# A change to a kernel

A Trainium2 kernel in raw Bass. Each change is traced through the code before it is run; then its result is given, and at the end why.

## The inputs

From the reference program:

~~~python
D_MODEL = 1024
BATCH = 1
SEQ = 512
DEPTH = 1
DEC_BATCH = 8
DEC_SEQ = 4
PAST_LEN = 2048
PAGE_SIZE = 128
CONV_W = D_MODEL // 2
CONV_K = 3
HEAD_DIM = 64
N_HEADS = (D_MODEL // 2) // HEAD_DIM
N_KV = 2
GROUP = N_HEADS // N_KV
ATT_W = N_HEADS * HEAD_DIM
KV_W = N_KV * HEAD_DIM
WINDOW = 128
Q_BLOCK = WINDOW
ATT_SCALE = HEAD_DIM ** -0.5
N_BRANCH = 2
IN_W = 3 * CONV_W + ATT_W + 2 * KV_W + N_BRANCH * D_MODEL
N_EXPERTS = 32
TOP_K = 4
D_FF = D_MODEL
SWIGLU_ALPHA = 1.702
SWIGLU_LIMIT = 7.0
MOE_BLOCK = 128
PLE_DIM = 256
RMS_EPS = 1e-5
kernel_name = "hybrid_gated_conv_swa_moe_step"
_drawn_inputs = setup_inputs
def setup_inputs(seed: int = 0) -> dict:
    key = jax.random.key(seed)
    ks = jax.random.split(key, 32)
    f32 = jnp.float32
    wb = min(WINDOW, PAST_LEN)
    nrm = lambda k, shape, s: jax.random.normal(k, shape, f32) * s
    gain = lambda k, shape: 1.0 + 0.01 * jax.random.normal(k, shape, f32)
    return {
        "x_prompt": nrm(ks[0], (BATCH, SEQ, D_MODEL), 1.0),
        "x_sample": nrm(ks[1], (DEC_BATCH, DEC_SEQ, D_MODEL), 1.0),
        "state_conv": nrm(ks[2], (DEPTH, DEC_BATCH, CONV_K - 1, CONV_W), 0.5),
        "cache_k": nrm(ks[3], (DEPTH, DEC_BATCH, wb, N_KV, HEAD_DIM), 1.0),
        "cache_v": nrm(ks[4], (DEPTH, DEC_BATCH, wb, N_KV, HEAD_DIM), 1.0),
        "p_prompt": nrm(ks[5], (DEPTH, BATCH, SEQ, PLE_DIM), 1.0),
        "p_sample": nrm(ks[6], (DEPTH, DEC_BATCH, DEC_SEQ, PLE_DIM), 1.0),
        "g_mix": gain(ks[7], (DEPTH, D_MODEL)),
        "w_in": nrm(ks[8], (DEPTH, D_MODEL, IN_W), D_MODEL ** -0.5),
        "conv_w": nrm(ks[9], (DEPTH, CONV_K, CONV_W), CONV_K ** -0.5),
        "sinks": nrm(ks[10], (DEPTH, N_HEADS), 0.5),
        "w_branch": nrm(ks[11], (DEPTH, N_BRANCH, CONV_W, D_MODEL), CONV_W ** -0.5),
        "w_out": nrm(ks[12], (DEPTH, D_MODEL, D_MODEL), D_MODEL ** -0.5),
        "g_ffn": gain(ks[13], (DEPTH, D_MODEL)),
        "w_router": nrm(ks[14], (DEPTH, D_MODEL, N_EXPERTS), D_MODEL ** -0.5),
        "b_router": nrm(ks[15], (DEPTH, N_EXPERTS), 0.01),
        "w_up": nrm(ks[16], (DEPTH, N_EXPERTS, D_MODEL, 2 * D_FF), D_MODEL ** -0.5),
        "b_up": nrm(ks[17], (DEPTH, N_EXPERTS, 2 * D_FF), 0.01),
        "w_down": nrm(ks[18], (DEPTH, N_EXPERTS, D_FF, D_MODEL), D_FF ** -0.5),
        "b_down": nrm(ks[19], (DEPTH, N_EXPERTS, D_MODEL), 0.01),
        "g_ple": gain(ks[20], (DEPTH, D_MODEL)),
        "w_ple_gate": nrm(ks[21], (DEPTH, D_MODEL, D_MODEL), D_MODEL ** -0.5),
        "w_ple": nrm(ks[22], (DEPTH, PLE_DIM, D_MODEL), PLE_DIM ** -0.5),
        "g_final": gain(ks[23], (D_MODEL,)),
    }
def setup_inputs(seed=0):
    import zlib
    import numpy as np
    out = dict(_drawn_inputs(seed))
    spreads = {}
    factors = {'b_up': 8.0, 'b_down': 8.0, 'g_ple': 200.0, 'g_final': 196.224}
    for name, (base, spread) in spreads.items():
        noise = np.random.default_rng([zlib.crc32(name.encode()), seed]).standard_normal(out[name].shape)
        drawn = base * np.exp(spread * noise) if base else spread * noise
        out[name] = __import__('jax').numpy.asarray(drawn.astype(out[name].dtype))
    for name, factor in factors.items():
        out[name] = (out[name] * factor).astype(out[name].dtype)
    return out
~~~

## The kernel

This version passes the check below. Parts that the changes do not touch are left out, as marked.

~~~python
import math
from contextlib import ExitStack
import numpy as np
import concourse.bass as bass
from concourse import mybir
F32 = mybir.dt.float32
F32R = mybir.dt.float32r
I32 = mybir.dt.int32
U32 = mybir.dt.uint32
ALU = mybir.AluOpType
ACT = mybir.ActivationFunctionType
AX_X = mybir.AxisListType.X
P = 128
D = 1024
KT = D // P
# ... lines 16 to 30 left out
WIN = 128
SCALE = HD ** -0.5
NEXP, TOPK = 32, 4
# ... lines 34 to 46 left out
SETS = 3
CAP = 32 * SETS
LAPS = (T - 1) // CAP
LB = 256
Z_CHUNKS = 9
PAIRS = 4
BR_CHUNKS = 3 * PAIRS
# ... lines 54 to 56 left out
UPC, DNC = 8, 4
BLK = UPC + DNC
PEEL = 3
MAXOVER = (T * TOPK - NEXP) // CAP
# ... lines 61 to 65 left out
TB = tiles_after(Z_CHUNKS + BR_CHUNKS - 1) + NT
# ... lines 67 to 69 left out
def build(nc, A, O):
    with ExitStack() as ctx:
        def sem(name):
            return ctx.enter_context(nc.semaphore(name))
        SB0 = (nc.sbuf_base + 31) // 32 * 32
        nc.alloc_sbuf_tensor("slab", [P, 212800 // 4], F32)
        def at(name, shape, dt, off):
            n = int(np.prod(shape[1:])) * 4
            assert off + n <= 212800, (name, off + n)
            return nc.alloc_sbuf_tensor_at(name, shape, dt, offset=SB0 + off)
        CB = CH * 4
# ... lines 81 to 84 left out
        R0 = 12 * CB
        R1 = R0 + 2 * KT * T * 4
        R2 = R1 + 2 * KT * T * 4
        RC = R2 + 39680
        aTh = at("aTh", [P, KT, T], F32R, R0)
        aTl = at("aTl", [P, KT, T], F32R, R0 + KT * T * 4)
# ... lines 91 to 104 left out
        S = at("S", [P, NH, 256], F32, XA)
# ... lines 106 to 128 left out
        hrow = at("hrow", [P, NT, D], F32, R0)
# ... lines 130 to 136 left out
        gff4 = at("gff4", [P, QD], F32, R0 + 26848)
        off = R0 + 20480
# ... lines 139 to 149 left out
        slot = at("slot", [P, NT * TOPK], F32, off); off += (NT * TOPK * 4 + 31) // 32 * 32
        mask = at("mask", [P, NT, NEXP], F32, off); off += (NT * NEXP * 4 + 31) // 32 * 32
        before = at("before", [P, NT, NEXP], F32, off); off += (NT * NEXP * 4 + 31) // 32 * 32
        all4 = at("all4", [P, 4, NEXP], F32, off); off += (4 * NEXP * 4 + 31) // 32 * 32
        over = at("over", [P, 2], F32, off); off += (32 + 31) // 32 * 32
        pos = at("pos", [P, 2], F32, off); off += (32 + 31) // 32 * 32
        oh16 = at("oh16", [P, 2, MAXOVER], F32, R0 + 34304)
        ohk = at("ohk", [P, 2, MAXOVER], F32, R0 + 34048)
        kov = at("kov", [P, 2], F32, R0 + 34240)
        tabE = at("tabE", [1, 64], I32, off); off += (256 + 31) // 32 * 32
        tabN = at("tabN", [1, 8], I32, off); off += (32 + 31) // 32 * 32
        assert off <= R1
        xT = at("xT", [P, KT, CAP], F32, R1 + 24576)
        xg = at("xg", [P, D], F32, R2 + 13824)
# ... lines 164 to 169 stand in the diff
        rank1 = at("rank1", [P, NT * TOPK, P], F32, R0)
        entry = at("entry", [P, NT * TOPK, 2, NB], F32, R0 + 10240)
        blk = at("blk", [P, NB], F32, R2 + 12416)
        padi = at("padi", [P, NB], F32, R2 + 4864)
        bup = at("bup", [8, 512], F32R, R2 + 5120)
        bsel = at("bsel", [8, SETS, P], F32R, R2 + 35328)
        bself = at("bself", [8, SETS * P], F32, R1 + 16384)
        hot0 = at("hot0", [P, NT, P], F32, R2 + 7168)
        ent0 = at("ent0", [P, NT], F32, R2 + 9728)
        pad0 = at("pad0", [P, 1], F32, R2 + 9760)
# ... lines 180 to 186 left out
        gT3 = at("gT3", [3 * NEXP, T], F32R, R0 + 30944)
# ... lines 188 to 191 left out
        pTh = at("pTh", [P, 2, SEQ], F32R, R0 + 27872)
        pTl = [at("pTl0", [P, SEQ], F32R, R0 + 31968), at("pTl1", [P, SEQ], F32R, R2 + 37152)]
# ... lines 194 to 197 left out
        xnb = at("xnb", [P, 3, D], F32, R0)
        yl = at("yl", [P, D], F32R, R0 + 12288)
        yh = at("yh", [P, D], F32R, R0 + 16384)
        gfin = at("gfin", [P, D], F32, R0 + 20480)
        nS = at("nS", [P, KT, TS], F32, R0 + 24576)
        gple = at("gple", [P, D], F32, R0 + 26848)
        gpl4 = at("gpl4", [P, QD], F32, R0 + 33120)
# ... lines 205 to 207 left out
        gate3 = at("gate3", [P, SETS], F32, R2 + 10144)
# ... lines 209 to 220 left out
        ident = small("ident", [P, P])
# ... lines 222 to 252 left out
        gside = small("gside", [P, SETS, NB + 1])
        assert off <= 212800, off
        ps = nc.alloc_psum_tensor("ps", [P, 8, 512], F32)
        def slot2(s):
            return ps[:, 2 * s:2 * s + 2, :].rearrange("p b n -> p (b n)")
# ... lines 258 to 265 left out
        tiles_done = sem("tiles_done")
# ... lines 267 to 344 left out
        bup_in = sem("bup_in")
        bd_in = sem("bd_in")
        b_one = sem("b_one")
        gsum_done = sem("gsum_done")
        gs_hi = sem("gs_hi")
        gs_lo = sem("gs_lo")
        gs_tr = sem("gs_tr")
        gs_ev = sem("gs_ev")
        bd_mm = sem("bd_mm")
# ... lines 354 to 365 stand in the diff
        yn_done = sem("yn_done")
        scattered = sem("scattered")
        p_in = sem("p_in")
        ple_in = sem("ple_in")
        pl_hi = sem("pl_hi")
        pl_lo = sem("pl_lo")
        pick_in = sem("pick_in")
        picked = sem("picked")
        yh_done = sem("yh_done")
# ... lines 375 to 407 left out
        def _(sp):
            for i in range(NT):
                src = A["x_prompt"][0, P * i:P * i + P] if i < 4 else A["x_sample"].rearrange("n t d -> (n t) d")
                sp.dma_start(xin[0:ROWS[i], i, :], src).then_inc(x_in[i], 16)
                if i == 0:
                    sp.dma_start(gmix[:], A["g_mix"].broadcast_to([P, D])).then_inc(g_in, 16)
                    sp.dma_start(ident[:], A["c_ident"]).then_inc(g_in, 16)
# ... lines 415 to 427 left out
            for src, dst in (("cache_k", "k_sample"), ("cache_v", "v_sample")):
                sp.dma_start(O[dst][0][:, 0:WIN - TDEC].rearrange("n w g d -> n (w g d)"),
# ... lines 430 to 450 left out
            sp.wait_ge(tiles_done, tiles_after(Z_CHUNKS + BR_CHUNKS - 2))
# ... lines 452 to 455 left out
            sp.wait_ge(tiles_done, tiles_after(Z_CHUNKS + BR_CHUNKS - 1))
# ... lines 457 to 476 left out
            for i in range(NT):
# ... lines 478 to 480 left out
                if i == NT - 1:
                    sp.wait_ge(tiles_done, TB)
# ... lines 483 to 504 left out
            for c in range(DNC):
                sp.dma_start(raw[UPC + c][:], w_dn[0, c]).then_inc(landed[UPC + c], 16)
# ... lines 507 to 512 left out
            def body(i, first):
                e_cur, e_prev = expert_of(i), expert_of(i - 1)
                sp.wait_ge(tiles_done, TB + 1 if first else TB + 12 * i - 15)
# ... lines 516 to 518 left out
                for l in range(UPC if first else BLK):
                    sp.wait_ge(tiles_done, TB + l + 1 if first else TB + 12 * i - 16 + l + 1)
                    if l < UPC:
                        src = w_up[bass.ds(e_cur, 1), l].rearrange("e p n -> (e p) n")
                    else:
                        src = w_dn[bass.ds(e_prev, 1), l - UPC].rearrange("e p n -> (e p) n")
                    sp.dma_start(raw[l][:], src).then_inc(landed[l], 16)
            body(1, True)
            body(2, False)
            sp.wait_ge(b_rnd, 2)
            sp.dma_start(gate_r[0][:], A["w_ple_chunks"][1]).then_inc(ple_in, 16)
            sp.wait_ge(tab_done, 1)
            end = sp.value_load(tabN[0:1, 0:1], min_val=NEXP, max_val=NEXP + MAXOVER)
            nb = sp.value_load(tabN[0:1, 1:2], min_val=NEXP - PEEL, max_val=NEXP + MAXOVER - PEEL) + PEEL
            with sp.Fori(PEEL, end) as i:
                body(i, False)
            e_prev = sp.value_load(tabE[0:1, bass.ds(nb - 1, 1)], min_val=0, max_val=NEXP - 1)
# ... lines 536 to 542 stand in the diff
            sp.dma_start(gple[:], A["g_ple"].broadcast_to([P, D])).then_inc(gf_in, 16)
            sp.wait_ge(act_rows, SETS * nb)
            for i in range(2):
                sp.dma_start(hq[i][:], h_dram[P * i:P * i + P]).then_inc(x_in[i], 16)
            for g in (2, 3, 4):
                sp.dma_start(gate_r[g - 1][:], A["w_ple_chunks"][g]).then_inc(landed[g + 2], 16)
            sp.wait_ge(xh_done, nb + 1)
            for i in range(2, NT - 1):
                sp.dma_start(hq[i][:], h_dram[P * i:P * i + P]).then_inc(x_in[i], 16)
            for j in range(4):
# ... lines 553 to 560 left out
            for i in range(NT - 1):
                dst = O["y_prompt"][0, P * i:P * i + P]
                for hf in range(2):
                    cols = slice(512 * hf, 512 * hf + 512)
                    sp.wait_ge(o_done, 2 * i + hf + 1)
                    sp.dma_start(dst[:, cols], hq[i][:, cols]).then_inc(out_done, 16)
            sp.wait_ge(o_done, 9)
            dst = O["y_sample"].rearrange("n t d -> (n t) d")
            for j in (0, 1):
                sp.dma_start(dst[:, QD * j:QD * j + QD], hq[4][TS * j:TS * j + TS]).then_inc(out_done, 16)
# ... lines 571 to 574 left out
        def _(pool):
# ... lines 576 to 580 left out
            def rows_from(index):
                nc.gpsimd.indirect_dma_start(xg[0:CAP], None, m_dram, bass.IndirectOffsetOnAxis(ap=index, axis=0),
                                             bounds_check=T - 1, oob_is_err=False).then_inc(gathered, 16)
# ... lines 584 to 588 left out
                nc.gpsimd.indirect_dma_start(h_dram, bass.IndirectOffsetOnAxis(ap=index, axis=0), yrow[0:CAP], None,
                                             bounds_check=T - 1, oob_is_err=False, compute_op=ALU.add).then_inc(scattered, 16)
            def scatter(i):
                pool.wait_ge(y_done, i + 1)
                pool.wait_ge(y_side, i + 1)
                nc.gpsimd.tensor_copy(ius[:], rowi[:, bass.ds(i, 1)]).then_inc(pool_set, 1)
                pool.drain()
                rows_to(ius[0:CAP, 0:1])
            pool.wait_ge(rows_out[1], 32)
            pool.wait_ge(rows_out[0], 96)
# ... lines 599 to 619 stand in the diff
            pool.wait_ge(scattered, 16 * nb - 32)
            scatter(nb - 2)
            pool.wait_ge(scattered, 16 * nb - 16)
        @block.scalar
        def _(act):
            def round_chunk(s, slot, land):
                act.wait_ge(landed[s], land)
                nc.scalar.activation(wh[slot][:], raw[s][:], ACT.Copy).then_inc(rounded, 1)
            def round_mix(c):
                if c >= SPL_MIX:
                    act.wait_ge(tiles_done, tiles_after(c - SPL_MIX))
                round_chunk(c % RAW_MIX, c % SPL_MIX, 16 * mix_uses(c))
            def round_wo(g):
                c = Z_CHUNKS + BR_CHUNKS + g
                if g == 0:
                    act.wait_ge(tiles_done, tiles_after(c - SPL_MIX))
                elif g == 1:
                    act.wait_ge(conv_out, 32)
                elif g == 2:
                    act.wait_ge(tiles_done, tiles_after(c - SPL_MIX - 1))
# ... lines 640 to 643 left out
            def x_stat(i):
# ... lines 645 to 648 left out
                nc.scalar.activation(slot2(3)[0:r, :], xin[0:r, i, :], ACT.Square, accum_out=ss[0:r, i:i + 1])\
# ... lines 650 to 653 left out
            def x_high(i):
                act.wait_ge(tr_done, i + 1)
                r = ROWS[i]
                nc.scalar.activation(aTh[:, :, P * i:P * i + r],
                                     slot2(X_SLOT[i])[:, 0:KT * r].rearrange("p (k n) -> p k n", k=KT), ACT.Copy)\
# ... lines 659 to 673 left out
            def z_copy(n):
                act.wait_ge(tiles_done, n + 1)
                src = slot2(n % 2).rearrange("p (b n) -> p b n", b=2)[:, :, 0:HALF]
# ... lines 677 to 689 left out
            def exps(n):
                lo = WIN if n == 0 else 0
                act.wait_ge(at_dv, 6 * n + 5)
                for h in range(NH):
                    nc.scalar.activation(S[:, h, lo:], S[:, h, lo:], ACT.Exp, bias=negm[:, h:h + 1], scale=SCALE,
                                         accum_out=den[:, h:h + 1])
                nc.scalar.activation(es[:], esi[:], ACT.Exp).then_inc(at_ex, 1)
            def probs(n):
                act.wait_ge(at_tr, n + 1)
                lo = 1 if n == 0 else 0
                nc.scalar.activation(PT[:, 0:8, :].rearrange("p (h k) q -> p h k q", k=2)[:, :, lo:, :],
                                     ps[:, 4:6, :].rearrange("p b (h k q) -> p (b h) k q", k=2, q=P)[:, :, lo:, :],
# ... lines 702 to 766 left out
            for dp in range(PAIRS):
                c = Z_CHUNKS + 3 * dp
                for r in range(2):
                    for u in range(2):
                        act.wait_ge(tiles_done, tiles_after(c + r - 1) + u + 1)
# ... lines 772 to 776 left out
                        src = slot2(2 * r + u).rearrange("p (b n) -> p b n", b=2)[:, :, 0:HALF]
# ... lines 778 to 798 left out
            def p_high():
                act.wait_ge(tr_done, NT + 1)
                nc.scalar.activation(pS[:], ps[:, 4, 0:2 * TS].rearrange("p (k t) -> p k t", k=2), ACT.Copy)
                nc.scalar.activation(pTh[:].rearrange("p k n -> p (k n)"), slot2(3), ACT.Copy).then_inc(th_done, 1)
# ... lines 803 to 813 left out
            def m_copy(i):
# ... lines 815 to 817 left out
                if i < NT - 1:
                    nc.scalar.activation(hTf[:, i % 2, :], slot2(2), ACT.Copy).then_inc(mtr_ev, 1)
                else:
                    nc.scalar.activation(hTf[:, i % 2, 0:KT * TS].rearrange("p (j b t) -> p b j t", b=2, t=TS),
                                         slot2(2)[:, 0:KT * TS].rearrange("p (b j t) -> p b j t", b=2, t=TS), ACT.Copy)\
# ... lines 823 to 826 left out
                    p_high()
                m_copy(i)
            act.wait_ge(folded, 1)
            nc.scalar.activation(std[:, 4:5], ps[:, 0, 300:301], ACT.Sqrt, scale=1.0 / D, bias=epsb[:, 0:1]).then_inc(std_done, 1)
            def pp_copy(n):
                i = PP_ORDER[n]
                act.wait_ge(pp_mm, n + 1)
                src = ps[:, PP_BANK[n]:PP_BANK[n] + 2, :].rearrange("p b n -> p (b n)")
                nc.scalar.activation(pp[:, i, 0:WF[i]], src[:, 0:WF[i]], ACT.Copy).then_inc(pp_ev, 1)
# ... lines 836 to 858 stand in the diff
                                     scale=gcol[0:CAP, bass.ds(b, 1)]).then_inc(y_done, 1)
            pp_copy(1)
            act.wait_ge(io_in, 32)
# ... lines 862 to 880 stand in the diff
            end = act.value_load(tabN[0:1, 0:1], min_val=NEXP, max_val=NEXP + MAXOVER)
            nb = act.value_load(tabN[0:1, 1:2], min_val=NEXP - PEEL, max_val=NEXP + MAXOVER - PEEL) + PEEL
            with act.Fori(PEEL, end) as i:
                body(i, False)
            def round_ple(g):
                if g == 1:
                    act.wait_ge(ple_in, 32)
                    act.wait_ge(pp_mm, NT)
                else:
                    act.wait_ge(landed[g + 2], 16 * nb + 16)
                nc.scalar.activation(gate_h[g - 1][:], gate_r[g - 1][:], ACT.Copy).then_inc(rounded, 1)
            round_ple(1)
            act.wait_ge(gsum_done, 1)
            nc.scalar.activation(gs3[:, :, 0:NEXP], gsum[:], ACT.Copy)
            nc.scalar.activation(gs3[:, :, NEXP:2 * NEXP], gsum[:], ACT.Copy).then_inc(gs_hi, 1)
            act.wait_ge(scattered, 16 * nb - 32)
            y_copy(nb - 2, TB + 12 * nb - 4)
# ... lines 898 to 904 stand in the diff
            nc.scalar.activation(yh[0:CAP, 0:2 * LB].rearrange("p (b n) -> p b n", b=2), ps[0:CAP, 3:5, 0:LB], ACT.Copy,
                                 scale=gate1[0:CAP, 0:1]).then_inc(yh_done, 1)
            nc.scalar.activation(yh[0:CAP, 2 * LB:3 * LB], ps[0:CAP, 5, 0:LB], ACT.Copy, scale=gate1[0:CAP, 0:1]).then_inc(yh_done, 1)
            act.wait_ge(yn_done, 1)
            nc.scalar.activation(yh[0:CAP, 3 * LB:], yn[0:CAP], ACT.Copy).then_inc(yh_done, 1)
            round_ple(2)
            def in_square(i):
                w = WF[i]
                act.wait_ge(h_add, i + 1)
# ... lines 914 to 937 left out
            def n_high(i):
# ... lines 939 to 945 left out
                if i < NT - 1:
                    nc.scalar.activation(nTh[:, i % 2].rearrange("p k n -> p (k n)"), slot2(2), ACT.Copy).then_inc(nhi, 1)
                else:
                    nc.scalar.activation(nS[:].rearrange("p (j b) t -> p b j t", b=2),
                                         slot2(2)[:, 0:KT * TS].rearrange("p (b j t) -> p b j t", b=2, t=TS), ACT.Copy).then_inc(nhi, 1)
# ... lines 951 to 960 left out
            for i in range(NT):
                act.wait_ge(rinv_in, i + 1)
                for hf in range(2 if i < NT - 1 else 1):
                    act.wait_ge(g_mm, 2 * i + hf + 1)
                    cols = slice(512 * hf, 512 * hf + (512 if i < NT - 1 else QD))
                    nc.scalar.activation(xnb[:, i % 3, cols], slot2(GATE_SLOT[i])[:, cols], ACT.Sigmoid,
# ... lines 967 to 986 left out
        def _(dve):
            def split(cnt, s, slot):
                dve.wait_ge(rounded, cnt)
                nc.vector.tensor_tensor(wl[slot][:], raw[s][:], wh[slot][:].bitcast(F32), ALU.subtract)\
# ... lines 991 to 1005 left out
            def x_low(i):
                dve.wait_ge(th_done, i + 1)
                tok = slice(P * i, P * i + ROWS[i])
                nc.vector.tensor_tensor(aTl[:, :, tok], slot2(X_SLOT[i])[:, 0:KT * ROWS[i]].rearrange("p (k n) -> p k n", k=KT),
# ... lines 1010 to 1028 left out
            def soft_a(n):
                lo = WIN if n == 0 else 0
# ... lines 1031 to 1035 left out
                for h in range(NH):
                    ins = nc.vector.scalar_tensor_tensor(
                        out=S[:, h, lo:], in0=negd[:, lo:], scalar=SLOPE[h] / SCALE,
                        in1=ps[:, 4 + h // 2, 256 * (h % 2) + lo:256 * (h % 2) + 256], op0=ALU.mult, op1=ALU.add)
                ins.then_inc(at_dv, 1)
                dve.wait_ge(at_dv, 6 * n + 1)
                nc.vector.tensor_reduce(mx[:], S[:, :, lo:], AX_X, ALU.max).then_inc(at_dv, 1)
# ... lines 1043 to 1048 left out
            def soft_b(n):
                lo = WIN if n == 0 else 0
# ... lines 1051 to 1057 left out
                for h in range(NH):
                    ins = nc.vector.tensor_scalar(S[:, h, lo:], S[:, h, lo:], rden[:, h:h + 1], None, ALU.mult)
                ins.then_inc(at_dv, 1)
            def probs(n):
                dve.wait_ge(at_tr, n + 1)
                lo = 1 if n == 0 else 0
                nc.vector.tensor_copy(PT[:, 8:16, :].rearrange("p (h k) q -> p h k q", k=2)[:, :, lo:, :],
                                      ps[:, 6:8, :].rearrange("p b (h k q) -> p (b h) k q", k=2, q=P)[:, :, lo:, :])\
# ... lines 1066 to 1072 left out
            def z_mult(n):
                dve.wait_ge(tiles_done, n + 1)
                src = slot2(n % 2).rearrange("p (b n) -> p b n", b=2)[:, :, 0:HALF]
# ... lines 1076 to 1112 left out
            def query_low(n):
                dve.wait_ge(zev_act, n + 1)
                src = slot2(n % 2).rearrange("p (b n) -> p b n", b=2)
# ... lines 1116 to 1200 left out
            for dp in range(PAIRS):
# ... lines 1202 to 1208 left out
                for u in range(2):
                    d = 2 * dp + u
                    dve.wait_ge(tiles_done, tiles_after(c + 1) + u + 1)
                    dve.wait_ge(sig_g, 4 * dp + 4)
                    for r in range(2):
                        src = slot2(2 * u + r).rearrange("p (b n) -> p b n", b=2)[:, :, 0:HALF]
# ... lines 1215 to 1237 left out
            def add_out(i):
                w = WF[i]
                dve.wait_ge(tiles_done, TB - NT + i + 1)
                nc.vector.tensor_tensor(hrow[:, i, 0:w], slot2(i % 2)[:, 0:w], hrow[:, i, 0:w], ALU.add).then_inc(wo_ev, 1)
# ... lines 1242 to 1336 left out
            nc.vector.scalar_tensor_tensor(out=slot[:], in0=lap[:], scalar=float(-CAP), in1=rk0[:], op0=ALU.mult, op1=ALU.add)\
# ... lines 1338 to 1361 left out
            def slot_hots(tiles):
                for i in tiles:
                    mine = slice(TOPK * i, TOPK * i + TOPK)
                    nc.vector.tensor_tensor(rank1[:, mine, :], iota[:].unsqueeze(1).broadcast_to([P, TOPK, P]),
                                            slot[:, mine].unsqueeze(2).broadcast_to([P, TOPK, P]), ALU.is_equal).then_inc(rank_hot, 1)
            def slot_table():
# ... lines 1368 to 1376 left out
                for g in range(SETS):
                    nc.vector.tensor_copy(gside[CAP:P, g, 0:NB], gcol[32 * g:32 * g + 32, 0:NB])
            def linear(i):
                for b in range(SETS):
                    dve.wait_ge(silu_done, SETS * i + b + 1)
                    src = ps[:, b, :].rearrange("p (n t) -> p n t", t=2)[:, :, 1]
                    nc.vector.tensor_scalar(gl[:, 1, b, :], src, LIMIT + 1.0, 1.0 - LIMIT, ALU.min, ALU.max).then_inc(lin_done, 1)
            def swiglu(i):
                for b in range(SETS):
                    dve.wait_ge(lin_done, SETS * i + b + 1)
                    nc.vector.scalar_tensor_tensor(out=arow[:, LB * b:LB * b + LB], in0=gl[:, 0, b, :], scalar=SILU_MAX, in1=gl[:, 1, b, :],
                                                   op0=ALU.min, op1=ALU.mult).then_inc(act_rows, 1)
            def side_rows(b, chunk_done):
                dve.wait_ge(tiles_done, chunk_done)
                for g in range(SETS):
# ... lines 1392 to 1400 stand in the diff
            swiglu(0)
            def body(i, first):
                if not first:
# ... lines 1404 to 1410 stand in the diff
            end = dve.value_load(tabN[0:1, 0:1], min_val=NEXP, max_val=NEXP + MAXOVER)
            nb = dve.value_load(tabN[0:1, 1:2], min_val=NEXP - PEEL, max_val=NEXP + MAXOVER - PEEL) + PEEL
            with dve.Fori(PEEL, end) as i:
                body(i, False)
            nc.vector.tensor_tensor(gpr[:], oneh[:], ev[:].rearrange("p i k -> p (i k)").unsqueeze(2).broadcast_to([P, NT * TOPK, NEXP]),
                                    ALU.mult).then_inc(r_step, 1)
            dve.wait_ge(r_step, b + 20)
            nc.vector.tensor_reduce(gsum[:], gpr[:].rearrange("p (i k) e -> p i e k", k=TOPK), AX_X, ALU.add).then_inc(gsum_done, 1)
            def split_ple(g):
# ... lines 1420 to 1425 stand in the diff
            dve.wait_ge(scattered, 16 * nb - 32)
            side_rows(nb - 2, TB + 12 * nb - 4)
            dve.wait_ge(pick_in, 1)
            for i in range(NT):
                r = ROWS[i]
                ins = nc.vector.tensor_scalar(Sel[:, P * i:P * i + r], iota[:, 0:r], float(P * i), idxf[:, 0:1], ALU.add, ALU.is_equal)
            ins.then_inc(picked, 1)
            dve.wait_ge(tiles_done, TB + 12 * nb)
            for g in range(SETS):
                ins = nc.vector.tensor_scalar(yn[32 * g:32 * g + 32, :], ps[CAP:P, 3 + g, 0:LB], gate3[CAP:P, g:g + 1], None, ALU.mult)
            ins.then_inc(yn_done, 1)
            dve.wait_ge(scattered, 16 * nb - 16)
# ... lines 1438 to 1447 left out
            def h_rows(i):
# ... lines 1449 to 1461 left out
                nc.vector.tensor_tensor(hq[i][:], slot2(BIAS_SLOT[i])[:, 0:w], hq[i][:], ALU.add).then_inc(h_add, 1)
# ... lines 1463 to 1470 left out
            def n_low(i):
# ... lines 1472 to 1481 left out
                nc.vector.tensor_tensor(nTl[:, i % 2].rearrange(flat), slot2(2), nTh[:, i % 2].bitcast(F32).rearrange(flat),
# ... lines 1483 to 1531 left out
        def _(pe):
# ... lines 1533 to 1538 left out
            def x_turn(i):
# ... lines 1540 to 1543 left out
                for k in range(KT):
                    ins = nc.tensor.transpose(slot2(X_SLOT[i])[:, r * k:r * k + r], xin[0:r, i, P * k:P * k + P], ident[0:r, 0:r])
# ... lines 1546 to 1563 left out
            first_half(0, 1).then_inc(tiles_done, 1)
            first_half(1, 1).then_inc(tiles_done, 1)
            def project(c, slots, tiles=(0, 1), between=()):
# ... lines 1567 to 1570 left out
                for u in tiles:
                    slots(u)
                    out = slot2(slot_of(c, u))
                    for k in range(KT):
                        lh, ll = w_h[:, k, P * u:P * u + P], w_l[:, k, P * u:P * u + P]
                        for w, a in ((lh, aTh), (lh, aTl), (ll, aTh)):
                            for b in range(2):
                                ins = mmul(out[:, 512 * b:512 * b + HALF], w, a[:, k, HALF * b:HALF * b + HALF],
                                           start=(k == 0 and a is aTh and w is lh),
                                           stop=(k == KT - 1 and w is ll), skip_group_check=False)
# ... lines 1581 to 1583 left out
                    ins.then_inc(tiles_done, 1)
# ... lines 1585 to 1600 left out
            def scores(n):
# ... lines 1602 to 1606 left out
                lo = WIN if n == 0 else 0
                for h in (*range(2, NH), 0, 1):
# ... lines 1609 to 1612 left out
                    keys = slice(P * (n - 1) + lo, P * (n + 1))
                    ins = three(ps[:, 4 + h // 2, 256 * (h % 2) + lo:256 * (h % 2) + 256], qTh[half, j, tok],
                                qTl[half, j, tok], kTh[half, keys], kTl[half, keys], True, True)
                ins.then_inc(at_sc, 1)
            def turn(n):
                pe.wait_ge(at_dv, 6 * n + 6)
                lo = 1 if n == 0 else 0
                for h in range(NH):
                    for kt in range(lo, 2):
                        ins = nc.tensor.transpose(ps[:, 4 + h // 2, 256 * (h % 2) + P * kt:256 * (h % 2) + P * kt + P],
                                                  S[:, h, P * kt:P * kt + P], ident[:])
                ins.then_inc(at_tr, 1)
            def values(n):
                lo = 1 if n == 0 else 0
                pe.wait_ge(at_ea, n + 1)
                pe.wait_ge(at_ed, n + 1)
                for g in range(NKV):
                    for j in range(GRP):
                        h = GRP * g + j
                        for kt in range(lo, 2):
                            ins = mmul(ps[HD * g:HD * g + HD, 4, P * j:P * j + P],
                                       vrow[:, n - 1 + kt, HD * g:HD * g + HD], PT[:, 2 * h + kt, :],
                                       start=(kt == lo), stop=(kt == 1))
# ... lines 1636 to 1645 left out
            def sample_turn():
                pe.wait_ge(at_dv, 31)
                for a in range(2):
                    nc.tensor.transpose(ps[:, 5, P * a:P * a + P], Ss[:, a, 0:P], ident[:])
                    ins = nc.tensor.transpose(ps[0:TS, 6, P * a:P * a + P], Ss[:, a, P:160], ident[:])
# ... lines 1651 to 1662 left out
            def conv_rows():
                pe.wait_ge(cst_done, 1)
                for c in range(CT):
                    ins = nc.tensor.transpose(ps[0:18, 4, P * c:P * c + P], cst[:, c, :], ident[:])
                ins.then_inc(cst_tr, 1)
            def sample_back():
                pe.wait_ge(sv_copy, 1)
                for a in range(2):
                    ins = nc.tensor.transpose(ps[:, 5, P * a:P * a + P], Ss[:, a, 0:P], ident[:])
                ins.then_inc(at_pv, 1)
            def new_rows():
# ... lines 1674 to 1676 left out
                for i in range(4):
                    nc.tensor.transpose(ps[:, 4, P * i:P * i + P], kvT[:, 1, P * i:P * i + P], ident[:])
                nc.tensor.transpose(ps[0:TS, 5, 0:P], kvT[:, 1, SEQ:T], ident[:])
                nc.tensor.transpose(ps[:, 5, P:2 * P], kvT[:, 0, SEQ - WIN:SEQ], ident[:])
                nc.tensor.transpose(ps[0:TS, 5, 2 * P:3 * P], kvT[:, 0, SEQ:T], ident[:]).then_inc(pre_pe, 1)
            pe.wait_ge(st_in, 16)
            for c in range(CT):
                ins = nc.tensor.transpose(ps[:, 4, 16 * c:16 * c + 16], strow[:, P * c:P * c + P], ident[0:16, 0:16])
            ins.then_inc(pre_pe, 1)
            pe.wait_ge(ck_in, 16)
            for n in range(NSEQ):
                ins = nc.tensor.transpose(ps[:, 5 + n // 4, P * (n % 4):P * (n % 4) + P], ckrow[:, n, :], ident[:])
# ... lines 1689 to 1718 left out
            for dp in range(PAIRS):
# ... lines 1720 to 1730 left out
                for u in range(2):
                    pe.wait_ge(sig_g, 4 * dp + 2 * (u + 1))
                    for r in range(2):
                        out = slot2(2 * u + r)
                        for k in range(CT):
                            lh, ll = w_h[:, CT * r + k, P * u:P * u + P], w_l[:, CT * r + k, P * u:P * u + P]
                            for w, y in ((lh, yTh), (lh, yTl), (ll, yTh)):
                                for b in range(2):
                                    ins = mmul(out[:, 512 * b:512 * b + HALF], w, y[:, CT * r + k, HALF * b:HALF * b + HALF],
                                               start=(k == 0 and w is lh and y is yTh), stop=(k == CT - 1 and w is ll))
                    ins.then_inc(tiles_done, 1)
            def out_rows(i):
# ... lines 1743 to 1746 left out
                if i == NT - 1:
                    pe.wait_ge(ms_done, KT)
                    for k in range(KT):
                        for part in (wo_h, wo_l):
                            for g in range(WO_CHUNKS):
                                j = WO_COL[g]
                                w = part[g][:].bitcast(F32).rearrange("p (k n) -> p k n", k=KT)
                                ins = mmul(ps[TS * j:TS * j + TS, 0, 0:QD], mS[:, k, :], w[:, k, :],
                                           start=(k == 0 and part is wo_h), stop=(k == KT - 1 and part is wo_l))
                        if k == 2:
                            h_turn(i - 1)
                    ins.then_inc(tiles_done, 1)
# ... lines 1759 to 1765 left out
                for n, (g, k) in enumerate(order):
# ... lines 1767 to 1775 left out
                    ins = three(slot2(i % 2)[0:r, col:col + 256], mTh[:, k, tok], mTl[:, k, tok],
# ... lines 1777 to 1783 left out
                ins.then_inc(tiles_done, 1)
            def p_turn():
                pe.wait_ge(p_in, 32)
                for k in range(2):
                    cols = slice(P * k, P * k + P)
                    nc.tensor.transpose(ps[:, 4, TS * k:TS * k + TS], prow[0:TS, 4, cols], ident[0:TS, 0:TS])
                    for i in range(NT - 1):
                        ins = nc.tensor.transpose(ps[:, 6 + k, P * i:P * i + P], prow[:, i, cols], ident[:])
                ins.then_inc(tr_done, 1)
            def h_turn(i):
# ... lines 1794 to 1798 left out
                for k in range(WF[i] // P):
                    ins = nc.tensor.transpose(slot2(2)[:, P * k:P * k + P], hrow[:, i, P * k:P * k + P], ident[:])
# ... lines 1801 to 1819 left out
            def project_ple(m, halves=(0, 1)):
# ... lines 1821 to 1823 left out
                if i == NT - 1:
                    for k in range(2):
                        for w in (p_h, p_l):
                            for j in range(4):
                                ins = mmul(ps[TS * j:TS * j + TS, PP_BANK[m], 0:QD], pS[:, k, :],
                                           w[:, k, QD * j:QD * j + QD].bitcast(F32),
                                           start=(k == 0 and w is p_h), stop=(k == 1 and w is p_l))
# ... lines 1831 to 1857 left out
                r = ROWS[i]
                ins = mmul(ps[:, 7, 0:1], hot0[0:r, i, :], ent0[0:r, i:i + 1], start=(i == 0), stop=(i == NT - 1))
            ins.then_inc(row0_mm, 1)
            pe.wait_ge(r_step, R0S + ROUT * NT + 1)
            mmul(ps[:, 6, 4:6], tri[:], over[:], start=True, stop=False)
            mmul(ps[:, 6, 5:6], ones[:], over[:, 0:1], start=False, stop=True).then_inc(rk_mm, 1)
            project_ple(2, (1,))
            pe.wait_ge(hot1_done, 1)
            for i in range(NT):
                r = ROWS[i]
# ... lines 1868 to 1884 stand in the diff
                if k == 0:
                    for b in range(SETS):
                        mmul(ps[:, b, :], bsel[:, b, :], bup[:], start=True, stop=False)
                for b in range(SETS):
                    for j, g, q in groups(b):
# ... lines 1890 to 1896 stand in the diff
                            side = 2 * SETS
                            a = acT[:, k, 32 * g:32 * g + 32] if k < side else acT[:, 2 * g + k - side, CAP:P]
                            ins = mmul(ps[32 * j:32 * j + 32, 3 + b, 0:LB], a, raw[slot][:, D * (k % 2) + LB * q:D * (k % 2) + LB * q + LB],
                                       start=(k == 0), stop=(k == KT - 1))
                ins.then_inc(tiles_done, 1)
            pe.wait_ge(r_step, R0S + ROUT * NT + 9)
            for c in range(2):
                mmul(ps[0:1, 3, 0:MAXOVER], code[:, 0:1], oh16[:, c, :], start=(c == 0), stop=(c == 1))
            for c in range(2):
# ... lines 1906 to 1908 left out
            ins.then_inc(rk_mm, 1)
            def slot_rows(tiles):
                for i in tiles:
                    r = ROWS[i]
                    pe.wait_ge(rank_hot, i + 1)
                    for k in range(TOPK):
                        n = TOPK * i + k
                        ins = mmul(ps[:, 4, 0:2 * NB], rank1[0:r, n, :], entry[0:r, n].rearrange("p c b -> p (c b)"),
                                   start=(n == 0), stop=(n == NT * TOPK - 1))
# ... lines 1918 to 1924 stand in the diff
            pe.wait_ge(row1_step, 2)
            for k in range(UPC):
                pe.wait_ge(landed[k], 16 * used[k] + 16)
                if k == 0:
                    pe.wait_ge(b_rnd, 2)
# ... lines 1930 to 1937 stand in the diff
            def body(i, first):
                for l in range(UPC):
                    pe.wait_ge(landed[l], 16 * used[l] + 16 * i + 16)
                    if l == 0:
                        pe.wait_ge(bup_in, 32 * i + 32)
# ... lines 1943 to 1953 stand in the diff
                    pe.wait_ge(y_done, i - 1)
# ... lines 1955 to 1961 stand in the diff
            nb = pe.value_load(tabN[0:1, 1:2], min_val=NEXP - PEEL, max_val=NEXP + MAXOVER - PEEL) + PEEL
            with pe.Fori(PEEL, end) as i:
# ... lines 1964 to 1977 stand in the diff
                        r = ROWS[i]
                        ins = nc.tensor.transpose(slot2(0)[0:3 * NEXP, P * i:P * i + r], gs3[0:r, i, :].bitcast(F32), ident[0:r, 0:r])
                    ins.then_inc(gs_tr, 1)
            def bias_rows(t):
                if t >= 2:
                    pe.wait_ge(h_add, 1 if t == 2 else t)
                if t == NT - 1:
                    for j in range(4):
                        mmul(ps[TS * j:TS * j + TS, 6, 0:QD], gT3[:, SEQ:T].bitcast(F32),
# ... lines 1987 to 1990 left out
            def last_rows(t):
                if t == NT - 1:
                    for y in (yh, yl):
                        for j in range(4):
                            ins = mmul(ps[TS * j:TS * j + TS, 6, 0:QD], Sel[0:CAP, SEQ:T].bitcast(F32),
                                       y[0:CAP, QD * j:QD * j + QD].bitcast(F32), start=False, stop=(y is yl))
                    ins.then_inc(bd_mm, 1)
                    return
                for n in range(2):
                    for y in (yh, yl):
                        if t == 0:
                            pe.wait_ge(yh_done if y is yh else yl_done, 2 * n + 1)
                        ins = mmul(ps[:, 2 * BIAS_SLOT[t] + n, :], Sel[0:CAP, P * t:P * t + P], y[0:CAP, 512 * n:512 * n + 512],
                                   start=False, stop=(y is yl))
# ... lines 2005 to 2007 left out
            def n_turn(i):
# ... lines 2009 to 2014 left out
                for k in range(WF[i] // P):
# ... lines 2016 to 2018 left out
                    ins = nc.tensor.transpose(slot2(2)[:, P * k:P * k + P], xnb[:, i % 3, P * k:P * k + P], ident[:])
                ins.then_inc(ntr, 1)
            def gates_of(i):
                r = ROWS[i]
                if i == NT - 1:
                    pe.wait_ge(nhi, i + 1)
                    pe.wait_ge(g_sig, 2 * (i - 1))
                    for k in range(KT):
                        for part in (gate_h, gate_l):
                            for g in range(4):
                                w = part[g][:].bitcast(F32).rearrange("p (k n) -> p k n", k=KT)
                                ins = mmul(ps[TS * g:TS * g + TS, 2 * GATE_SLOT[i], 0:QD], nS[:, k, :], w[:, k, :],
                                           start=(k == 0 and part is gate_h), stop=(k == KT - 1 and part is gate_l))
# ... lines 2032 to 2039 left out
                for g in range(4):
# ... lines 2041 to 2044 left out
                    for k in range(KT):
                        if i == 0 and g == 0 and k % 4 == 0:
                            pe.wait_ge(nlo if k else nlo_half, 1)
                        ins = three(slot2(GATE_SLOT[i])[:, 256 * g:256 * g + 256], nTh[:, i % 2, k, :], nTl[:, i % 2, k, :],
# ... lines 2049 to 2076 left out
def kernel(**inputs):
# ... lines 2078 to 2107 left out
    O = {n: nc.dram_tensor(n, s, F32, kind="ExternalOutput").ap() for n, s in OUTS.items()}
# ... lines 2109 to 2111 left out
def constants():
# ... lines 2113 to 2132 left out
    bsel = np.zeros((8, SETS, P))
    for b in range(SETS):
        bsel[[b, 4 + b], b, 0:CAP] = 1
        bsel[[SETS, 4 + SETS], b, CAP:] = 1
    out = {
# ... lines 2138 to 2140 left out
        "c_pad": T + 1 + p, "c_bsel": bsel.reshape(8, SETS * P),
# ... lines 2142 to 2145 left out
~~~

## The check

Each version is built for the chip and then run in the instruction-level simulator with its race detector on. The run must end, and the outputs must be finite and agree with the reference within bounds. A version can fail by a data race, a semaphore race, a deadlock, NaN or inf, wrong values, a read of memory that it has not written, or a refusal by the build. The simulator fills memory that was never written with NaN and refuses most reads of bytes that still belong to an earlier tile.

## Change 1, to the kernel above

~~~diff
--- before.py
+++ after.py
@@ -164,6 +164,7 @@
         gl = at("gl", [P, 2, SETS, LB], F32, R1)
         arow = at("arow", [P, SETS * LB], F32, R0)
         acT = at("acT", [P, 2 * SETS, P], F32, R0 + 4096)
+        acT2 = at("acT2", [P, 2 * SETS, P], F32, R0 + 8192)
         yrow = at("yrow", [P, D], F32, R0 + 12288)
         Bsel = at("Bsel", [P, NT * TOPK, NB], F32, R2)
         iota = at("iota", [P, P], F32, R2 + 4352)
@@ -354,12 +355,10 @@
         h_add = sem("h_add")
         h_out = sem("h_out")
         gathered = sem("gathered")
-        tx_done = sem("tx_done")
         xh_done = sem("xh_done")
         lin_done = sem("lin_done")
         silu_done = sem("silu_done")
         act_rows = sem("act_rows")
-        ta_done = sem("ta_done")
         ah_done = sem("ah_done")
         y_done = sem("y_done")
         y_side = sem("y_side")
@@ -536,7 +535,7 @@
             for l in range(DNC):
                 sp.wait_ge(tiles_done, TB + 12 * nb - 16 + l + 1)
                 sp.dma_start(raw[l][:], w_dn[bass.ds(e_prev, 1), l].rearrange("e p n -> (e p) n")).then_inc(landed[l], 16)
-            sp.wait_ge(tx_done, nb + 1)
+            sp.wait_ge(xh_done, nb + 1)
             for g in range(3):
                 sp.dma_start(bd3[NEXP * g:NEXP * g + NEXP].bitcast(F32), bs_dram[:, g % 2, 2 * FF:]).then_inc(bd_in, 16)
             sp.wait_ge(scattered, 16 * nb - 16)
@@ -599,21 +598,21 @@
             pool.wait_ge(row0_step, 2)
             rows_from(iug[0:CAP, 0:1])
             pool.wait_ge(row1_step, 2)
-            pool.wait_ge(tx_done, 1)
+            pool.wait_ge(xh_done, 1)
             rows_from(ius[0:CAP, 0:1])
             pool.wait_ge(tab_done, 1)
             end = pool.value_load(tabN[0:1, 0:1], min_val=NEXP, max_val=NEXP + MAXOVER)
             nb = pool.value_load(tabN[0:1, 1:2], min_val=NEXP - PEEL, max_val=NEXP + MAXOVER - PEEL) + PEEL
             pool.wait_ge(row_step, 5)
             for b in range(2, PEEL + 1):
-                pool.wait_ge(tx_done, b)
+                pool.wait_ge(xh_done, b)
                 rows_from(rowi[0:CAP, b:b + 1])
             pool.wait_ge(h_out, 16 * NST)
             pool.wait_ge(y_done, 1)
             pool.wait_ge(y_side, 1)
             rows_to(rowi[0:CAP, 0:1])
             with pool.Fori(PEEL, end) as i:
-                pool.wait_ge(tx_done, i + 1)
+                pool.wait_ge(xh_done, i + 1)
                 gather(i + 1)
                 pool.wait_ge(scattered, 16 * i - 32)
                 scatter(i - 2)
@@ -836,23 +835,12 @@
             pp_copy(0)
             act.wait_ge(r_step, R0S + ROUT * (NT - 1) + 3)
             nc.scalar.activation(ev[:], ev[:], ACT.Exp).then_inc(r_exp, 1)
-            def xh_copy(b, up_done):
-                act.wait_ge(tx_done, b + 1)
-                if up_done is not None:
-                    act.wait_ge(tiles_done, up_done)
-                nc.scalar.activation(xT[:], slot2(3).rearrange("p (k n) -> p k n", n=P)[:, :, 0:CAP], ACT.Copy).then_inc(xh_done, 1)
             def silu(i, up_done):
                 act.wait_ge(tiles_done, up_done)
                 act.wait_ge(act_rows, SETS * i)
                 for b in range(SETS):
                     src = ps[:, b, :].rearrange("p (n t) -> p n t", t=2)[:, :, 0]
                     nc.scalar.activation(gl[:, 0, b, :], src, ACT.Silu, scale=ALPHA).then_inc(silu_done, 1)
-            def ah_copy(i):
-                act.wait_ge(ta_done, i + 1)
-                for b in range(2):
-                    lo, hi = (0, 4) if b == 0 else (4, 2 * SETS)
-                    nc.scalar.activation(acT[:, lo:hi, :].rearrange("p k n -> p (k n)"), ps[:, 6 + b, 0:P * (hi - lo)], ACT.Copy)\
-                      .then_inc(ah_done, 1)
             def y_copy(b, chunk_done):
                 act.wait_ge(tiles_done, chunk_done)
                 nc.scalar.activation(yrow[0:CAP, 0:SETS * LB].rearrange("p (b n) -> p b n", b=SETS), ps[0:CAP, 3:6, 0:LB], ACT.Copy,
@@ -862,19 +850,15 @@
             nc.scalar.activation(bsel[:].rearrange("r b m -> r (b m)"), bself[:], ACT.Copy).then_inc(b_rnd, 1)
             pp_copy(2)
             pp_copy(3)
-            xh_copy(0, None)
             pp_copy(4)
             act.wait_ge(rows_out[1], 32)
             act.wait_ge(rows_out[0], 96)
-            xh_copy(1, TB + 8)
             silu(0, TB + 8)
             def body(i, first):
                 if not first:
                     if not (isinstance(i, int) and i == 2):
                         act.wait_ge(scattered, 16 * i - 32)
                     y_copy(i - 2, TB + 12 * i - 4)
-                ah_copy(i - 1)
-                xh_copy(i + 1, TB + 12 * i + 4)
                 silu(i, TB + 12 * i + 4)
             body(1, True)
             body(2, False)
@@ -898,7 +882,6 @@
             nc.scalar.activation(idxf[:], padi[:, bass.ds(nb - 1, 1)], ACT.Copy)
             nc.scalar.activation(gate1[:], gcol[:, bass.ds(nb - 1, 1)], ACT.Copy)
             nc.scalar.activation(gate3[CAP:P], gside[CAP:P, :, bass.ds(nb - 1, 1)].rearrange("p s b -> p (s b)"), ACT.Copy).then_inc(pick_in, 1)
-            ah_copy(nb - 1)
             act.wait_ge(gs_tr, 1)
             nc.scalar.activation(gT3[:], slot2(0)[0:3 * NEXP, 0:T], ACT.Copy).then_inc(gs_ev, 1)
             act.wait_ge(tiles_done, TB + 12 * nb)
@@ -1392,9 +1375,27 @@
                     ins = nc.vector.tensor_scalar(yrow[32 * g:32 * g + 32, SETS * LB:], ps[CAP:P, 3 + g, 0:LB],
                                                   gside[CAP:P, g, bass.ds(b, 1)], None, ALU.mult)
                 ins.then_inc(y_side, 1)
+            def turn_x(b, up_done):
+                dve.wait_ge(gathered, 16 * b + 16)
+                if up_done is not None:
+                    dve.wait_ge(tiles_done, up_done)
+                for g in range(SETS):
+                    for r in range(4):
+                        ins = nc.vector.transpose(xT[32 * r:32 * r + 32, :, 32 * g:32 * g + 32],
+                                                  xg[32 * g:32 * g + 32, :].rearrange("p (k n) -> p k n", n=P)[:, :, 32 * r:32 * r + 32])
+                ins.then_inc(xh_done, 1)
+            def turn_act(dst, i):
+                dve.wait_ge(act_rows, SETS * i + SETS)
+                for g in range(4):
+                    for r in range(4):
+                        ins = nc.vector.transpose(dst[32 * r:32 * r + 32, :, 32 * g:32 * g + 32],
+                                                  arow[32 * g:32 * g + 32, :].rearrange("p (k n) -> p k n", n=P)[:, :, 32 * r:32 * r + 32])
+                ins.then_inc(ah_done, 1)
             second_rows()
+            turn_x(0, None)
             slot_entries()
             slot_hots(range(0, NT))
+            turn_x(1, TB + 8)
             linear(0)
             slot_table()
             dve.wait_ge(h_out, 16 * NST)
@@ -1404,7 +1405,9 @@
                     if not (isinstance(i, int) and i == 2):
                         dve.wait_ge(scattered, 16 * i - 32)
                     side_rows(i - 2, TB + 12 * i - 4)
+                turn_act(acT, i - 1)
                 linear(i)
+                turn_x(i + 1, TB + 12 * i + 4)
                 swiglu(i)
             body(1, True)
             body(2, False)
@@ -1420,6 +1423,7 @@
                 dve.wait_ge(rounded, NM + g)
                 nc.vector.tensor_tensor(gate_l[g - 1][:], gate_r[g - 1][:], gate_h[g - 1][:].bitcast(F32), ALU.subtract)\
                   .then_inc(split_done, 1)
+            turn_act(acT2, nb - 1)
             dve.wait_ge(gs_hi, 1)
             nc.vector.tensor_tensor(gs3[:, :, 2 * NEXP:], gsum[:], gs3[:, :, 0:NEXP].bitcast(F32), ALU.subtract).then_inc(gs_lo, 1)
             split_ple(1)
@@ -1868,17 +1872,6 @@
                 ins = mmul(ps[:, 3, 200:201], hot1[0:r, i, :], ent1[0:r, i:i + 1], start=(i == 0), stop=(i == NT - 1))
             ins.then_inc(row1_mm, 1)
             project_ple(3, (0,))
-            def tx(b):
-                pe.wait_ge(gathered, 16 * b + 16)
-                for k in range(KT):
-                    ins = nc.tensor.transpose(slot2(3)[:, P * k:P * k + CAP], xg[0:CAP, P * k:P * k + P], ident[0:CAP, 0:CAP])
-                ins.then_inc(tx_done, 1)
-            def ta(i):
-                for u in range(2 * SETS):
-                    if u % 2 == 0:
-                        pe.wait_ge(act_rows, SETS * i + u // 2 + 1)
-                    ins = nc.tensor.transpose(slot2(3)[:, P * u:P * u + P], arow[:, P * u:P * u + P], ident[:])
-                ins.then_inc(ta_done, 1)
             def groups(b):
                 return [(j, j, b) for j in range(SETS)] + [(SETS, b, SETS)]
             def up_chunk(k):
@@ -1890,7 +1883,7 @@
                         ins = mmul(ps[32 * j:32 * j + 32, b, :], xT[:, k, 32 * g:32 * g + 32], raw[k][:, 512 * q:512 * q + 512],
                                    start=False, stop=(k == UPC - 1))
                 ins.then_inc(tiles_done, 1)
-            def down_chunk(c, slot):
+            def down_chunk(acT, c, slot):
                 for k in (2 * c, 2 * c + 1):
                     for b in range(SETS):
                         for j, g, q in groups(b):
@@ -1918,7 +1911,6 @@
                 if i == NT - 1:
                     ins.then_inc(row_mm, 1)
             project_ple(3, (1,))
-            tx(0)
             project_ple(4)
             pe.wait_ge(pp_ev, 4)
             pe.wait_ge(tab_done, 1)
@@ -1930,8 +1922,6 @@
                     pe.wait_ge(bup_in, 32)
                     pe.wait_ge(xh_done, 1)
                 up_chunk(k)
-                if k == UPC - 1:
-                    tx(1)
             pe.wait_ge(pp_ev, NT)
             pe.wait_ge(ent_done, 1)
             slot_rows(range(NT))
@@ -1943,11 +1933,7 @@
                         pe.wait_ge(lin_done, SETS * i)
                         pe.wait_ge(xh_done, i + 1)
                     up_chunk(l)
-                    if l == 3:
-                        ta(i - 1)
-                    if l == UPC - 1:
-                        pe.wait_ge(ah_done, 2 * i)
-                        tx(i + 1)
+                pe.wait_ge(ah_done, i)
                 if first:
                     pe.wait_ge(row_step, 5)
                 else:
@@ -1955,7 +1941,7 @@
                     pe.wait_ge(y_side, i - 1)
                 for c in range(DNC):
                     pe.wait_ge(landed[UPC + c], 16 * i)
-                    down_chunk(c, UPC + c)
+                    down_chunk(acT, c, UPC + c)
             body(1, True)
             body(2, False)
             end = pe.value_load(tabN[0:1, 0:1], min_val=NEXP, max_val=NEXP + MAXOVER)
@@ -1964,14 +1950,12 @@
                 body(i, False)
             pe.wait_ge(lin_done, SETS * nb)
             pe.wait_ge(xh_done, nb + 1)
-            ta(nb - 1)
+            pe.wait_ge(ah_done, nb)
             pe.wait_ge(y_done, nb - 1)
             pe.wait_ge(y_side, nb - 1)
             for c in range(DNC):
                 pe.wait_ge(landed[c], 16 * used[c] + 16 * nb + 16)
-                if c % 2 == 0:
-                    pe.wait_ge(ah_done, 2 * nb - 1 + c // 2)
-                down_chunk(c, c)
+                down_chunk(acT2, c, c)
                 if c == 1:
                     pe.wait_ge(gs_lo, 1)
                     for i in range(NT):
~~~

### Trace

1. Hunks in order.
- Allocation: `acT2`, [128, 6, 128] F32, 3072 bytes at R0+8192.
- Semaphores: `tx_done` and `ta_done` go.
- SP: the `bd3` load waits on `xh_done` nb+1.
- Pool: gathers wait on `xh_done`.
- ACT: `xh_copy` and `ah_copy` go, with their reads of banks 6 and 7.
- DVE: `turn_x` (xg to xT, `xh_done`) and `turn_act` (arow to acT or acT2, `ah_done`) are added and called in the prologue, body and tail.
- PE: `tx` and `ta` go. `down_chunk` takes the activation buffer. `ah_done` becomes i in the body and nb in the tail.

2. Space. arow is R0..R0+3072, acT is R0+4096..7168, acT2 is R0+8192..11264 and yrow starts at R0+12288. Live neighbours do not meet. acT2 lies over hrow, rank1 (to R0+10240), the head of entry, and the later xnb (R0..12288). rank1 and entry are last read by `slot_rows`, which feeds `slot_table`. DVE also waits `h_out` before `swiglu(0)`, so the first acT2 write is far behind them. xnb belongs to the final rows; `h_add` there depends on `last_rows`, which PE issues after its last `down_chunk`. The placement of gs3, gsum, gpr and the gate buffers is in left-out lines.

3. Is the index mapping of `turn_x` right? Input `xg[32g:32g+32]` viewed as (k, n) and cut to n = 32r..32r+31 has shape [32, 8, 32]; the output `xT[32r:32r+32, :, 32g:32g+32]` has the same shape. The skill page on VectorE says its transpose works on independent 32x32 blocks, so output [p, k, q] = input [q, k, p]. That gives xT[32r+p, k, 32g+q] = xg[32g+q, 128k+32r+p], what the PE transpose with `[:, 0:CAP]` gave. Tokens 0..95 are covered by g = 0..2 and features by r = 0..3. Each instruction has one SBUF input and starts at 0, 32, 64 or 96. The page does not rule on fp32 or the three-dimensional pattern; the free size of 256 is eight whole blocks.

4. Mapping of `turn_act`. g = 0..3 covers all 128 rows of arow, side rows 96..127 included, and k = 0..5 covers 768 columns. The result is dst[32r+p, k, 32g+q] = arow[32g+q, 128k+32r+p]. `down_chunk` reads `acT[:, k, 32*g:...]` and `acT[:, 2*g+k-side, CAP:P]`; all were written. `swiglu` writes all partitions of arow first.

5. Is xT overwritten under PE? Block 0 reaches TB+8. Body i ends at TB+8+12i, and its up part ends at TB+12i+4. `turn_x(1, TB+8)` follows the up part of block 0. For i = 1, `turn_x(2, TB+16)` follows chunk 8 of body 1; for i = 10 the wait is TB+124, again exactly the up part; for i = nb-1 it is TB+12nb-8. PE's `xh_done` i+1 is met by `turn_x(i)` alone, since `turn_x(b)` brings the count to b+1. Both directions are covered.

6. First write of xT, `turn_x(0, None)`. It lies at R1+24576..27648 and used to be written after PE's `tx(0)`. Now it needs `gathered` 16. That gather follows `rows_out[1]` 32 and `rows_out[0]` 96 on Pool plus `row0_step`, whose routing results depend on all rows. Older row stores and mix operands are finished. `project_ple` may still be running, but `project_ple(4)` already came after `tx(0)` with the same weights, so those weights cannot share these bytes.

7. xg. Pool's gather b waits `xh_done` b, meaning `turn_x(b-1)` has finished reading: 1 before `ius`, 2 and 3 in the peel, i+1 before gather i+1, with nb before the last. DVE waits `gathered` 16b+16, with one gather in flight, so no partial count from another DMA can satisfy it. SP's `bd3` load waits nb+1, after `turn_x(nb)`.

8. acT overwrite. In body 2, `side_rows(0, TB+20)` waits for the down part of body 1 before `turn_act(acT, 1)`. In body i the wait is TB+12i-4, the end of body i-1, which read acT for block i-2. The tail's `turn_act` comes ahead of `side_rows(nb-2)`, while PE may still be in the down part of body nb-1; it writes acT2, so nothing collides. PE's tail reads acT2 after `ah_done` nb.

9. arow. `turn_act(i-1)` waits `act_rows` 3i, a real semaphore after the swiglu writes. `swiglu(i)` overwrites arow only after `lin_done` 3i+1, whose instruction is behind `turn_act(i-1)` on VectorE, which the skill page on PSUM calls strict FIFO.

10. Deadlock? PE body i up needs `turn_x(i)` from DVE body i-1, which needs gather i; Pool issues it after `xh_done` i. DVE body i: side_rows needs PE's previous down part; `turn_act(i-1)` needs only its own rows; linear and `turn_x(i+1)` need PE's up part, which PE finishes before waiting `ah_done` i. For body 1, PE waits `row_step` 5, produced by `slot_table`, which needs `slot_rows`; PE issues that after block 0's up part, and `turn_x(1)` asks only TB+8 and gather 1. Pool's gather 2 follows `row_step` 5, gather 3 follows `turn_x(2)`, and `scatter(0)` comes later with `y_done` 1. DVE body 2 waits gather 3 after `side_rows(0)`: no cycle.

11. Tail. DVE does `turn_act(acT2)`, waits `gs_hi`, writes gs_lo, splits, then `side_rows(nb-2)`. ACT reaches `gs_hi` from `gsum_done` and round_ple(1). PE waits `y_side` nb-1, then `gs_lo` after c = 1. None loops back.

12. Waits lost with removed ACT blocks. ACT used to write xT itself before `round_ple(1)`; now DVE's `turn_x(nb)` may run beside that write of gate_h[0]. Would they overlap? gate_h's address is in a left-out line. gs3 is written after `gsum_done`, which is behind `turn_x(nb)`, so it is ordered. `silu` keeps its own `tiles_done` and `act_rows` waits.

13. PSUM. Banks 6 and 7 lose users only. The gs3 transposes into slot 0 still follow `lin_done` 3nb. No new operand is in PSUM.

14. Weighing. Every printed chain closes. The riskiest new access is the early tail write of acT2, closed by its separate buffer and by `pe.wait_ge(ah_done, nb)`. What remains is unprinted placement (gate_h[0] against xT, scratch against acT2) and builder acceptance of the 3-D fp32 transpose. The forecast is a pass.

Verdict before the run: it passes the check (chance of passing: 82 in 100).

### Result

The version failed with a data race.

~~~text
RaceCondition: Single-core race (core 0)
READ(gate1_186) without proper synchronization with prior op WRITE(gate1_186) which is Activation instruction #320, but this READ is only synchronized with Activation instructions through #318.
Prior Instruction I-1312 : ACT Activation out=[dt.float32@gate1_186_set:[[1, 128], [1, 1]]] in=[dt.float32@gcol_220_set:R[Activation_tmp_1310][[55, 128], [1, 1]], 0, 1, 0] func=ActivationFunctionType.Copy 
Current Instruction I-1325 : ACT Activation wait:S[tiles_done]>=R[Activation_tmp_1322] out=[dt.float32r@yh_179_set:[[1024, 96], [1, 512]]] in=[dt.float32@ps_set+1536:[[4096, 96], [512, 2], [1, 256]], 0, dt.float32@gate1_186_set:[[1, 96], [1, 1]], 0] func=ActivationFunctionType.Copy  update:S[yh_done]++1
~~~

## Trying a fix

The prior write is ACT #320, the tail copy of a `gcol` column into `gate1`. The current read, I-1325, is the first `yh` activation, scaled by `gate1`; it waits only for `tiles_done`, which proves ACT through #318, likely `y_copy(nb - 2)`, whose `y_done` PE awaited. Before the change, `ah_copy(nb - 1)` stood behind the `gate1` copy; its `ah_done` preceded PE's last down chunks, so `tiles_done` at `TB + 12 * nb` also covered #320. Deleting that ACT call moved `ah_done` to VectorE and cut the chain; queue order is no substitute. The repair must put a completion of an ACT instruction at or after #320 before the read. The `gate3` copy directly behind `gate1` already raises `pick_in`, so ACT can wait for it. `idxf` and `gate3` are read by VectorE behind `pick_in`.

~~~diff
--- before.py
+++ after.py
@@ -885,4 +885,5 @@
             act.wait_ge(gs_tr, 1)
             nc.scalar.activation(gT3[:], slot2(0)[0:3 * NEXP, 0:T], ACT.Copy).then_inc(gs_ev, 1)
+            act.wait_ge(pick_in, 1)
             act.wait_ge(tiles_done, TB + 12 * nb)
             nc.scalar.activation(yh[0:CAP, 0:2 * LB].rearrange("p (b n) -> p b n", b=2), ps[0:CAP, 3:5, 0:LB], ACT.Copy,
~~~

`pick_in` reaches 1 when the `gate3` copy, issued after the `gate1` copy on the same in-order engine, completes, so the first `yh` read and the second one behind it are ordered. The increment precedes the new wait in ACT's own stream and needs nothing later, so no deadlock arises, and VectorE's wait for at least 1 is unaffected. The remaining risk is a second lost order behind this message, chiefly in unprinted placements such as `gate_h[0]` or later tail rows. Chance of passing: 83 in 100.

The patched version passed the check.

The run confirms that the added wait closes the reported race and that no other fault shows in this check; the patched version was not run on a chip. It cures the fault with one wait. Placed after the `gT3` copy, it does not hold that copy back, and it takes back nothing of the change. The numbering of ScalarE's instructions is not printed, so naming `y_copy(nb - 2)` as #318 is inferred from the code: only the `idxf` copy stands between it and the `gate1` copy.

## Why change 1 failed

Off TensorE, the checker does not count queue order alone as completion of an engine's compute instructions; a same-engine read of data they wrote needs a semaphore path or an explicit drain. Before the change, the increments of `ah_copy(nb - 1)`, PE's waits for `2 * nb - 1` and `2 * nb`, and ScalarE's wait on `tiles_done` made that path.

On a chip harm is unlikely, but this was not run: the Trainium skill's VectorE page reports stale scalars between neighbouring instructions, and here the `gate3` and `gT3` copies intervene. It measured one intervening VectorE op as enough; for ScalarE no such figure is used here.

The trace in hindsight. Step 12 went wrong. Under "Waits lost with removed ACT blocks" it looked at `gate_h[0]` and `silu`, and never at what followed the removed `ah_copy(nb - 1)`: the reads of `gate1`. Step 1 listed the removal, and step 11 walked the tail only for deadlock. No step asked whether ScalarE's own write of `gate1` was proved complete before ScalarE read it. Step 14's "Every printed chain closes" is false for the same reason.

The printed code was enough. Apart from `gs_ev`, the only increment that ScalarE makes after the `gate1` write and before its read is `pick_in`, and VectorE's answers to it are `picked` and `yn_done`. PE's printed tail loop has no wait on `gs_ev`, so `tiles_done` at `TB + 12 * nb` does not carry it. ScalarE waits for `yn_done` only after the two copies that read `gate1`. The Trainium skill's VectorE page says that program order does not make a same-engine read-after-write safe, and reports stale reads of a ScalarE accumulator output used as the next operation's `scale`.

The counts in steps 5 and 7 hold.

To carry over. When a block of work moves off an engine, list the later accesses, on that engine and on others, that depend on its earlier work, its reads of data it wrote itself included. For each, find the semaphore wait, direct or through other engines, that proves the earlier work complete; the removed block's increments may have been that proof.
